# A change to a kernel

A Trainium2 kernel in raw Bass. Each change is traced through the code before it is run; then its result is given, and at the end why.

## The inputs

From the reference program:

~~~python
D_MODEL = 2048
BATCH = 1
SEQ = 256
DEPTH = 1
HEAD_DIM = 64
NSA_WIDTH = D_MODEL // 2
NSA_HEADS = NSA_WIDTH // HEAD_DIM
NSA_KV_HEADS = NSA_HEADS // 4
NSA_KV_WIDTH = NSA_KV_HEADS * HEAD_DIM
CMP_BLOCK = 32
CMP_STRIDE = 16
CMP_HIDDEN = 4 * HEAD_DIM
SEL_BLOCK = 64
SEL_TOPK = 16
WINDOW = 512
Q_BLOCK = 128
SEL_FORCE = 1.0e4
MLSTM_WIDTH = D_MODEL // 4
MLSTM_HEADS = 4
MLSTM_HEAD_DIM = MLSTM_WIDTH // MLSTM_HEADS
MLSTM_CHUNK = 64
MLSTM_CONV = 4
CONV_CHANNELS = D_MODEL // 4
CONV_WIDTH = 31
MIX_WIDTH = NSA_WIDTH + MLSTM_WIDTH + CONV_CHANNELS
IN_SPLITS = (NSA_WIDTH, NSA_KV_WIDTH, NSA_KV_WIDTH, NSA_KV_WIDTH, NSA_KV_WIDTH, NSA_KV_WIDTH, NSA_KV_WIDTH, 3 * NSA_HEADS, MLSTM_WIDTH, MLSTM_WIDTH, MLSTM_WIDTH, MLSTM_WIDTH, MLSTM_HEADS, MLSTM_HEADS, 2 * CONV_CHANNELS)
IN_WIDTH = sum(IN_SPLITS)
N_GROUPS = 4
EXPERTS_PER_GROUP = 8
N_EXPERTS = N_GROUPS * EXPERTS_PER_GROUP
EXPERT_HIDDEN = D_MODEL // 4
TOP_K_INNER = 2
MOE_BLOCK = 128
NORM_EPS = 1e-6
~~~

The reference program's inputs, by name, type and shape:

~~~text
x: float32 [1, 256, 2048]
attn_norm_g: float32 [1, 2048]
w_in: float32 [1, 2048, 5688]
cmp_pos_k: float32 [1, 32, 64]
cmp_w1_k: float32 [1, 2048, 256]
cmp_w2_k: float32 [1, 256, 64]
cmp_pos_v: float32 [1, 32, 64]
cmp_w1_v: float32 [1, 2048, 256]
cmp_w2_v: float32 [1, 256, 64]
nsa_out_g: float32 [1, 1024]
mlstm_conv_w: float32 [1, 4, 1024]
mlstm_conv_b: float32 [1, 1024]
mlstm_i_bias: float32 [1, 4]
mlstm_f_bias: float32 [1, 4]
mlstm_out_g: float32 [1, 512]
conv_w: float32 [1, 31, 512]
conv_b: float32 [1, 512]
conv_ln_g: float32 [1, 512]
conv_ln_b: float32 [1, 512]
w_out: float32 [1, 2048, 2048]
ffn_norm_g: float32 [1, 2048]
router_w_group: float32 [1, 2048, 4]
router_b_group: float32 [1, 4]
router_w_expert: float32 [1, 2048, 32]
router_b_expert: float32 [1, 4, 8]
expert_w_gate: float32 [1, 32, 2048, 512]
expert_w_up: float32 [1, 32, 2048, 512]
expert_w_down: float32 [1, 32, 512, 2048]
final_norm_g: float32 [2048]
~~~

## The kernel

This version passes the check below. Parts that the changes do not touch are left out, as marked.

~~~python
from contextlib import ExitStack
import concourse.bass as bass
import numpy as np
from concourse import mybir
F32 = mybir.dt.float32
I32 = mybir.dt.int32
ALU = mybir.AluOpType
ACT = mybir.ActivationFunctionType
AX = mybir.AxisListType.X
P = 128
T = 256
TT = T // P
D = 2048
DK = D // P
DH = 64
HEADS, GROUPS, HPG = 16, 4, 4
CMP_N, CMP_J = 15, 16
# ... lines 18 to 24 left out
RING = 6
CHUNKS = 6
BLOCKS = 9
KINDS = {"fixed": [32, 32], "twin": [128], "pair": [64, 64], "mixed": [64, 32, 32], "small": [32] * 4}
GROUP_ORDER = ["fixed", "small", "mixed", "twin", "small", "mixed", "mixed", "mixed", "mixed", "mixed", "mixed"]
QUADS = [KINDS[kind] for kind in GROUP_ORDER]
# ... lines 31 to 39 left out
def ranks():
    wide, small = 1, 1 + sum(w == 64 for q in range(1, len(QUADS)) if GROUP_ORDER[q] != "twin" for w in QUADS[q])
    for s in range(NV):
        if s < STATIC:
            yield E - STATIC + s
        elif s == TWIN:
            yield 0
        elif WIDTH_AT[s] == 64:
            yield wide
            wide += 1
        else:
            yield small
            small += 1
# ... lines 53 to 58 left out
def scatters_at(s):
# ... lines 60 to 63 left out
    if q == twin + 1:
        put_off = [(q % 2, t, cols) for t in range(TT) for cols in (1, 0)]
        late = [((q - 1) % 2, t, cols) for t in range(TT) for cols in (1, 0)]
        return [put_off, late[0:2], late[2:4], []][i]
    if q == len(QUADS) - 1:
        ahead = [((0, 1), (0, 0)), ((1, 1), (1, 0)), ()][i]
        return [((q - 1) % 2, t, cols) for t, cols in ahead]
    todo = {2: [((0, 1), (0, 0)), ((1, 1), (1, 0))], 3: [((0, 1), (0, 0)), ((1, 1),), ((1, 0),)],
            4: [((0, 1),), ((1, 1),), ((0, 0),), ((1, 0),)]}[len(QUADS[q])][i]
    return [((q - 1) % 2, t, cols) for t, cols in todo]
ADDS = [(s, *g) for s in range(NV) for g in scatters_at(s)]
EARLY = len(ADDS)
ADDS += [(NV - 1, (len(QUADS) - 1) % 2, t, cols) for t in range(TT) for cols in (1, 0)]
# ... lines 77 to 90 left out
def added_by(n, cols):
    return max([m for m in range(n) if ADDS[m][3] == cols], default=-1) + 1
def added_by_part(n, t, cols):
    return [m for m in range(n) if ADDS[m][2:] == (t, cols)]
# ... lines 95 to 99 left out
WIDTH = dict(q=1024, kc=256, vc=256, ks=256, vs=256, kw=256, vw=256, gate=48, mq=512, mk=512, mv=512, mo=512,
             mi=4, mf=4, ca=512, cg=512)
COL = dict(zip(WIDTH, np.cumsum([0] + list(WIDTH.values()))[:-1].tolist()))
SMALL = WIDTH["gate"] + WIDTH["mi"] + WIDTH["mf"]
SLABS = ["cg0", "cg1", "ca0", "ca1", "mq0", "mq1", "mk0", "mk1", "small", "kc0", "vc0", "ks0", "kw0",
         "w1k", "w1v", "vs0", "q0", "q1", "q2", "q3", "vw0", "mv0", "mv1", "mo0", "mo1"]
def projection_units():
# ... lines 107 to 113 stand in the diff
                units.append((n, part, "hidden", 0, 0))
        elif part == "q":
            if s % 2:
                units += [(n, part, "heads", s // 2, i) for i in range(HPG)]
        else:
            units += [(n, part, "columns", s, i) for i in range(2)]
    return units
UNITS = projection_units()
# ... lines 122 to 129 left out
LATE = units_before("mv")
# ... lines 131 to 138 left out
SPARE, ASIDE, RESULTS, RESIDUAL = RING, RING + 1, RING + 2, RING + 3
TURN = [SPARE, 3, 4, 0, 5, 1, 2]
SLOT_OF = TURN[0:5] + [RESULTS] + TURN[5:7] + [ASIDE, RESIDUAL]
# ... lines 142 to 145 left out
    return max([h for h in range(g) if SLOT_OF[h] == SLOT_OF[g]], default=None)
PAR = {}
_at = 0
for _name, _n in (("nsa_g", 8), ("ml_g", 4), ("mconv_w", 32), ("mconv_b", 8), ("conv_b", 4),
                  ("ln_g", 4), ("ln_b", 4), ("pos_k", 16), ("pos_v", 16)):
    PAR[_name] = _at
    _at += _n
PAR_ROWS = _at
# ... lines 154 to 163 stand in the diff
STEPS = [(0, 1), (1, 1), (0, 0), (1, 0)]
BLOCKS_OF = [[(br, k) for k in range(t + 1) for br in range(2)] + [(2, 0)] for p, t in STEPS]
PAIRS_BY = [sum(len(b) for b in BLOCKS_OF[:s]) for s in range(len(STEPS) + 1)]
TILES_BY = [sum(2 * HPG * (t + 1) for p, t in STEPS[:s]) for s in range(len(STEPS) + 1)]
LATE_STEPS = (len(UNITS) - LATE) * DK
SLOPES = [2.0 ** (-8.0 * (h + 1) / HEADS) for h in range(HEADS)]
def build(nc, x, attn_norm_g, w_in, cmp_pos_k, cmp_w1_k, cmp_w2_k, cmp_pos_v, cmp_w1_v, cmp_w2_v, nsa_out_g,
          mlstm_conv_w, mlstm_conv_b, mlstm_i_bias, mlstm_f_bias, mlstm_out_g, conv_w, conv_b, conv_ln_g,
          conv_ln_b, w_out, ffn_norm_g, router_w_group, router_b_group, router_w_expert, router_b_expert,
          expert_w_gate, expert_w_up, expert_w_down, final_norm_g, out):
    with ExitStack() as ctx:
# ... lines 175 to 179 left out
        ring = sb("ring", [P, RING, DK, 256])
        x1 = sb("x1", [P, TT, D])
        spare = sb("spare", [P, DK * 256])
        ident = sb("ident", [P, P])
        ones = sb("ones", [P, P])
        upto = sb("upto", [P, P])
        before = sb("before", [P, P])
        small_c = sb("small_c", [P, 8])
        EPS_C, LN_EPS_C, ONE_C, ZERO_C = (small_c[:, i:i + 1] for i in range(4))
# ... lines 189 to 193 left out
        ffn_gk = sb("ffn_gk", [P, DK])
        ssq = sb("ssq", [P, TT, 4])
        rout_b = sb("rout_b", [P, EG + E])
        roww = sb("roww", [P, DK, EG + E])
# ... lines 198 to 200 left out
        mix = mb("mix", [P, DK, T])
# ... lines 202 to 205 left out
        hT = mb("hT", [P, DK, T])
# ... lines 207 to 211 left out
        gates = mb("gates", [P, TT, SMALL])
        fi_b = mb("fi_b", [P, 8])
        attn_gc = mb("attn_gc", [P, DK])
# ... lines 215 to 221 left out
        dist_c = mb("dist_c", [P, TT, 16])
        av_ln = vals[:, 1, 1, 0:P]
        av_hd = mb("av_hd", [P, P])
        ml = mb("ml", [P, 12, TT, ML_H])
        gmb = mb("gmb", [P, ML_H, 3, P])
        prow, trow = gmb[:, 0, 0, :], gmb[:, 0, 1, :]
        kcv = gmb[:, :, :, :].rearrange("p a b c -> p (a b c)")[:, 0:1024].rearrange("p (a b) -> p a b", a=4)
# ... lines 229 to 234 stand in the diff
        att = spare[:, :]
        cin = att[:, 0:CT * 286].rearrange("p (c t) -> p c t", c=CT)
        m_in = att[:, 1152:1152 + 8 * 259].rearrange("p (c t) -> p c t", c=8)
        blk = att[:, 1152:1152 + 2 * CMP_J * 60].rearrange("p (b j n) -> p b j n", b=2, j=CMP_J)
        sc = [tile.rearrange("p (g h b k) -> p g h b k", g=2, h=HPG, b=2)
              for tile in (att[:, :], x1[:, :, :].rearrange("p t d -> p (t d)"))]
        osq = hid[:, :]
# ... lines 242 to 244 left out
        XG = sb("XG", [P, 2, DK, P])
        xn = sb("xn", [P, TT, DK, P])
# ... lines 247 to 299 left out
        const_step = sem("const_step")
        consts_ready = sem("consts_ready")
# ... lines 302 to 314 left out
        unit_done = sem("unit_done")
        unit_saved = sem("unit_saved")
# ... lines 317 to 322 left out
        act_step = sem("act_step")
# ... lines 324 to 456 left out
        for n in range(len(SLABS)):
            slot_total[n % RING] += 16
            slab_at.append(slot_total[n % RING])
        out_at = []
        for first, _ in OUT_SLOTS:
            slot_total[first] += 16 * OUT_DMAS
            out_at.append(slot_total[first])
        @block.sync
        def _(sp):
# ... lines 466 to 475 left out
            for n, name in enumerate(SLABS):
                if n == 0:
                    continue
                if n >= RING:
                    sp.wait_ge(unit_done, units_through(n - RING))
                dst = ring[:, n % RING, :, :]
                if name == "small":
                    gate = COL["gate"]
                    ig = COL["mi"]
                    sp.dma_start(dst[:, :, 0:48], w_in_v[:, :, gate:gate + 48]).then_inc(small_loaded, 16)
                    sp.dma_start(dst[:, :, 48:56], w_in_v[:, :, ig:ig + 8]).then_inc(w_loaded[n % RING], 16)
                elif name in w1_v:
                    sp.dma_start(dst, w1_v[name]).then_inc(w_loaded[n % RING], 16)
                else:
                    c = COL[name[:-1]] + 256 * int(name[-1])
                    sp.dma_start(dst, w_in_v[:, :, c:c + 256]).then_inc(w_loaded[n % RING], 16)
            def load_chunk(e, n, c):
# ... lines 493 to 496 left out
                for dst, src in chunk_parts(e, c, SLOT_OF[g]):
                    sp.dma_start(dst, src).then_inc(e_loaded[SLOT_OF[g]], 16)
            def load_last_down(e, half):
# ... lines 500 to 503 left out
                dst = whole(SLOT_OF[g]).rearrange("p (j n) -> p j n", j=4)
                if half == 0:
                    sp.dma_start(dst, src).then_inc(e_loaded[SLOT_OF[g]], 16)
                    return
                sp.dma_start(dst[:, 0:2, :], src[:, 0:2, :]).then_inc(e_loaded[SLOT_OF[g]], 16)
                sp.dma_start(dst[:, 2:4, :], src[:, 2:4, :]).then_inc(last_loaded, 16)
            def load_half(c, half):
                slot = SLOT_OF[CHUNKS + c]
                src = (gate_v, up_v)[c % 2][E - STATIC + 1:E - STATIC + 2, c // 2].rearrange("e p n -> (e p) n")
                dst = aside_halves[half] if slot == ASIDE else whole(slot)[:, 2048 * half:2048 * half + 2048]
                sp.dma_start(dst, src[:, 2048 * half:2048 * half + 2048]).then_inc(e_loaded[slot], 16)
            last_use = {n % RING: units_through(n) for n in range(len(SLABS))}
            for m, pair in enumerate(OUT_SLOTS):
# ... lines 517 to 523 left out
                for half, s in enumerate(pair):
                    cols = slice(512 * m + 256 * half, 512 * m + 256 * half + 256)
                    for p in range(2):
                        for g in range(2):
                            sp.dma_start(ring[64 * g:64 * g + 64, s, 4 * p:4 * p + 4, :],
                                         wo_heads[p, g, :, :, cols]).then_inc(w_loaded[pair[0]], 16)
                    sp.dma_start(ring[:, s, 8:16, :], wo_rest[:, :, cols]).then_inc(w_loaded[pair[0]], 16)
# ... lines 531 to 550 left out
            def overflow():
                sp.wait_ge(blocks_ready, 3)
                wanted = sp.value_load(blk_i[0:1, 3 * BLOCKS:3 * BLOCKS + 1], min_val=0, max_val=BLOCKS)
                with sp.If(wanted > 0):
                    with sp.Fori(0, BLOCKS) as b:
                        with sp.If(wanted > b):
# ... lines 557 to 559 left out
                            for c in range(CHUNKS):
                                for dst, src in chunk_parts(bass.ds(e, 1), c, CHUNK_SLOT[c]):
                                    sp.dma_start(dst, src).then_inc(ov_loaded[c], 16)
# ... lines 563 to 584 left out
        def _(pool):
            done = [0]
            def step(ins):
                done[0] += 1
                ins.then_inc(const_step, 1)
                pool.wait_ge(const_step, done[0])
# ... lines 591 to 593 left out
            step(pool.memset(ident[:, :], 0.0))
            triangle(ident[:, :], 0, 1.0, -1, 1, ALU.not_equal)
# ... lines 596 to 598 left out
            pool.memset(hid[:, :], 0.0).then_inc(consts_ready, 1)
# ... lines 600 to 616 left out
            for h in (0, 64):
                step(pool.memset(av_hd[h:h + 64, h:h + 64], 1.0 / DH))
            step(pool.iota(countdown[:, :], [[-1, E]], base=E, channel_multiplier=0,
                           allow_small_or_imprecise_dtypes=True))
            step(pool.iota(slot_id[:, :], [[1, SLOTS]], base=0, channel_multiplier=0,
                           allow_small_or_imprecise_dtypes=True))
            step(pool.iota(row_id[:, :], [[0, 1]], base=0, channel_multiplier=1,
# ... lines 624 to 629 stand in the diff
            step(pool.memset(fold, 0.0))
            for r in (0, 64):
                copy = pool.tensor_copy(fold[r:r + EG + E, :], ident[r:r + EG + E, r:r + EG + E])
                if r == 0:
                    step(copy)
                else:
                    copy.then_inc(fold_ready, 1)
# ... lines 637 to 660 left out
            for h in range(2):
                pool.tensor_tensor(fold4[:, 32 * h:32 * h + 32], ident[:, 64 * h:64 * h + 32],
                                   ident[:, 64 * h + 32:64 * h + 64], ALU.add).then_inc(slots_ready, 1)
        @block.tensor
        def _(pe):
# ... lines 666 to 669 left out
            def turn_input(f, t):
                for k in (2 * f, 2 * f + 1):
                    mm = pe.transpose(PS[:, 2 + f % 6, (k % 2) * T + t * P:(k % 2) * T + (t + 1) * P],
                                      x1[:, t, k * P:(k + 1) * P], ident[:, :])
                if t == TT - 1:
                    mm.then_inc(h_turned, 1)
            pe.wait_ge(consts_ready, 1)
            pe.wait_ge(gain_first, 16)
            pe.transpose(PS[:, 1, 0:DK], trow[0:DK, :], ident[0:DK, 0:DK]).then_inc(gain_turned, 1)
# ... lines 679 to 682 left out
            def first_products(k):
# ... lines 684 to 686 left out
                for u in range(2):
                    mm = pe.matmul(PS[:, unit_bank(u), 0:T], ring[:, 0, k, u * P:(u + 1) * P], hT[:, k, :],
                                   start=(k == 0), stop=(k == DK - 1))
                    if k == DK - 1:
# ... lines 691 to 693 left out
            for k in range(DK):
# ... lines 695 to 705 left out
                if k < DK - 1:
                    mm.then_inc(first_used, 1)
            def turn_params():
# ... lines 709 to 711 left out
                pe.transpose(PS[:, 6, 0:PAR_ROWS], prow[0:PAR_ROWS, :], ident[0:PAR_ROWS, 0:PAR_ROWS])
                pe.transpose(PS[:, 7, 0:TAP_ROWS], trow[0:TAP_ROWS, :], ident[0:TAP_ROWS, 0:TAP_ROWS])\
# ... lines 714 to 719 left out
            def forget_sum():
                pe.wait_ge(forget_step, 4)
                pe.wait_ge(consts_ready, 2)
# ... lines 723 to 726 left out
            def ln_mean():
# ... lines 728 to 732 left out
            def ln_square():
# ... lines 734 to 753 left out
            def mlstm_turn():
                pe.wait_ge(cmp_saved, 1)
                for h in range(ML_H):
                    pe.wait_ge(s_ready, h + 1)
                    for i in range(3):
                        mm = pe.transpose(PS[:, 4 + h, i * P:(i + 1) * P], gmb[:, h, i, :], ident[:, :])
                    mm.then_inc(s_turned, 1)
            @piece
            def mlstm_values():
                pe.wait_ge(unit_saved, units_with("mv"))
                pe.wait_ge(biased, TILES_BY[-1])
                for h in range(ML_H):
                    pe.wait_ge(sT_ready, h + 1)
                    v, b, c = slice(h * ML_D, (h + 1) * ML_D), 2 + h // 2, h % 2 * T
                    pe.matmul(PS[:, b, c:c + P], gmb[:, h, 0, :], mv[:, 0, v], start=True, stop=True)
                    pe.matmul(PS[:, b, c + P:c + T], gmb[:, h, 1, :], mv[:, 0, v], start=True, stop=False)
                    pe.matmul(PS[:, b, c + P:c + T], gmb[:, h, 2, :], mv[:, 1, v], start=False, stop=True)\
                        .then_inc(num_done, 1)
            @piece
            def mlstm_columns():
                pe.wait_ge(hm_norm, 1)
                for h in range(ML_H):
                    for t in range(TT):
                        c = h % 2 * T + t * P
                        mm = pe.transpose(PS[:, 2 + h // 2, c:c + P], mo[:, t, h * ML_D:(h + 1) * ML_D], ident[:, :])
                    mm.then_inc(hm_turned, 1)
            @piece
            def hidden_columns():
                pe.wait_ge(unit_saved, units_with("w1v"))
                pe.wait_ge(s_ready, ML_H)
                for k in range(2):
                    mm = pe.transpose(PS[:, 4, k * P:(k + 1) * P], hid[:, k * P:(k + 1) * P], ident[:, :])
# ... lines 786 to 793 left out
                        pe.matmul(PS[half:half + 64, 5, 0:60], w2[:, 0, k, :], hT2[:, k, 0:60],
                                  start=(k == 0), stop=(k == 1))
                for g in range(GROUPS):
                    for k in range(2):
                        mm = pe.matmul(PS[0:CMP_N, 6, g * DH:(g + 1) * DH],
                                       hT2[:, k, 64 + g * CMP_N:64 + (g + 1) * CMP_N], w2[:, 1, k, :],
                                       start=(k == 0), stop=(k == 1))
                mm.then_inc(cmp_done, 1)
# ... lines 802 to 809 stand in the diff
                    pe.wait_ge(blk_ready, 1)
                if u >= 4:
                    pe.wait_ge(unit_saved, u - 3 if u < LATE else max(u - 1, LATE))
                w = ring[:, n % RING, :, :]
                b = PS[:, unit_bank(u), :]
                for k in range(DK):
# ... lines 816 to 823 stand in the diff
                                           ring[:, n % RING - 1 + g, k, i * DH:(i + 1) * DH], hT[:, k, :],
                                           start=(k == 0), stop=(k == DK - 1))
                        continue
                    elif kind == "hidden":
                        for half in range(2):
                            mm = pe.matmul(b[64 * half:64 * half + 60, 0:256], blk[:, half, k, :],
                                           ring[:, (n - 1 + half) % RING, k, :], start=(k == 0), stop=(k == DK - 1))
                        continue
                    else:
                        dst, lhs, rhs = b[:, 0:T], w[:, k, i * P:(i + 1) * P], hT[:, k, :]
                    mm = pe.matmul(dst, lhs, rhs, start=(k == 0), stop=(k == DK - 1))
                mm.then_inc(unit_done, 1)
            for u in range(LATE):
# ... lines 837 to 840 left out
                for piece in BETWEEN_PE.get(u, []):
                    pieces[piece]()
            pe.wait_ge(unit_saved, LATE)
            pe.wait_ge(cmp_saved, 1)
            late, pairs = [0], [0]
            def late_step():
                u, k = LATE + late[0] // DK, late[0] % DK
                n, part, kind, s, i = UNITS[u]
                if k == 0:
                    pe.wait_ge(w_loaded[n % RING], slab_at[n])
                    pe.wait_ge(unit_saved, max(u - 1, LATE))
                mm = pe.matmul(PS[:, unit_bank(u), 0:256], hT[:, k, i * P:(i + 1) * P], ring[:, n % RING, k, :],
                               start=(k == 0), stop=(k == DK - 1))
                if k == DK - 1:
# ... lines 855 to 872 left out
            def turned(s, j):
                br, k = BLOCKS_OF[s][j]
                for g in range(2):
# ... lines 876 to 878 left out
                    for i in range(HPG):
                        if br < 2:
                            mm = pe.transpose(PS[:, 4 + g, i * P:(i + 1) * P],
                                              sc[s % 2][:, g, i, br, k * P:(k + 1) * P], ident[:, :])
                        else:
                            mm = pe.transpose(PS[0:16, 4 + g, i * P:(i + 1) * P], sc_c[:, s % 2, g, i, :],
                                              ident[:, :])
                    mm.then_inc(p_turned, 1)
            def weighted(s, j):
# ... lines 888 to 893 left out
                for g in range(2):
                    G, rhs = 2 * p + g, pT_of[n % 2][:, g, :]
                    lhs = vals[:, br, k, G * DH:(G + 1) * DH] if br < 2 else vcs[0:CMP_N, G, :]
                    mm = pe.matmul(PS[64 * g:64 * g + 64, 6 + s % 2, :], lhs, rhs if br < 2 else rhs[0:CMP_N],
# ... lines 898 to 956 left out
            pe.wait_ge(unit_saved, len(UNITS))
# ... lines 958 to 968 left out
            def turn_chunk(m, tokens=(1, 0)):
                pe.wait_ge(out_added, TT * (m + 1) if 0 in tokens else TT * m + 1)
                for f in range(2):
                    if m:
                        pe.wait_ge(xnT_ready, 2 * m + f - 1)
                    for j in (2 * f, 2 * f + 1):
                        for t in tokens:
                            mm = pe.transpose(PS[:, 2 + f, (j % 2) * T + t * P:(j % 2) * T + (t + 1) * P],
                                              x1[:, t, 512 * m + j:512 * (m + 1):4], ident[:, :])
                    if 0 in tokens:
                        mm.then_inc(xn_turned, 1)
            def route_chunk(m):
                pe.wait_ge(xnT_ready, 2 * (m + 1))
                for k in range(4 * m, 4 * m + 4):
                    r = 64 * (k % 2)
                    mm = pe.matmul(PS[r:r + EG + E, 0, 0:T], roww[:, k, :], xnT[:, k - 4 * m, :],
                                   start=(k < 2), stop=(k >= DK - 2))
# ... lines 986 to 1030 left out
            def sort_turn():
                pe.wait_ge(wgt_ready, 1)
                for j, table in enumerate((rank, wgt)):
                    for t in range(TT):
                        mm = pe.transpose(PS[0:E, 5, (2 * j + t) * P:(2 * j + t + 1) * P], table[:, t, :], ident[:, :])
# ... lines 1036 to 1068 left out
            def gate_up_small(c, part, column, slots):
                last = []
                for pair in (0, 2):
                    for u in range(2):
# ... lines 1073 to 1077 left out
                        last.append(mm)
                return last[2:4]
            def hidden_turn(width=SLOTS):
                for k in range(4):
                    h = Hs[:, 256 * (k // 2) + k % 2:256 * (k // 2 + 1):2]
                    if width == 32:
                        mm = pe.matmul(PS[:, 1, k * P:k * P + 64], h, fold4[:, :], start=True, stop=True)
                        continue
                    mm = pe.transpose(PS[:, 1, k * P:(k + 1) * P], h, ident[:, :])
# ... lines 1087 to 1120 left out
            def scatter(n, blocks=(0, 1)):
                at, buf, t, cols = ADDS[n]
                if 0 in blocks:
# ... lines 1124 to 1126 left out
                    if added_by(n, cols):
                        pe.wait_ge(sc_added, added_by(n, cols))
# ... lines 1129 to 1322 left out
            def overflow():
                wanted = pe.value_load(blk_i[0:1, 3 * BLOCKS:3 * BLOCKS + 1], min_val=0, max_val=BLOCKS)
                with pe.If(wanted > 0):
                    with pe.Fori(0, BLOCKS) as b:
                        with pe.If(wanted > b):
# ... lines 1328 to 1341 left out
                            for t in range(TT):
                                if t == 0:
                                    pe.wait_ge(ov_act, b * OV_ACT + 7)
                                mm = pe.transpose(PS[:, 6, t * P:(t + 1) * P], selw[:, t, 0:P], ident[:, :])
# ... lines 1346 to 1361 left out
                            for i in range(4):
                                t, cols = i // 2, i % 2
                                if i >= 2:
                                    pe.wait_ge(ov_dve, b * OV_DVE + i)
                                for c in range(2):
                                    mm = pe.matmul(PS[:, OV_BANK[i] + c, :], SW[0:SLOTS, OV_BUF, t * P:(t + 1) * P],
                                                   Y2[0:SLOTS, OV_BUF, (2 * cols + c) * 512:(2 * cols + c + 1) * 512],
# ... lines 1369 to 1375 left out
            for s in range(NV):
                if s == STATIC:
                    pe.wait_ge(blocks_ready, 3)
                if s == NV - 1:
                    last_expert(s)
                    continue
                gates_of(s)
                if s == 0:
# ... lines 1384 to 1390 left out
                    continue
                if s == FIRST[1] - 1:
# ... lines 1393 to 1399 left out
                    continue
# ... lines 1401 to 1408 left out
        def _(act):
            def load_rows(dst, src, done=par_loaded):
                act.dma_start(dst, src).then_inc(done, 16)
            def at(name, n):
                return prow[PAR[name]:PAR[name] + n, :]
            load_rows(trow[0:DK, :], attn_norm_g[0].rearrange("(k p) -> k p", p=P), gain_first)
            act_n = [0]
            def step(ins):
                act_n[0] += 1
                ins.then_inc(act_step, 1)
                act.wait_ge(act_step, act_n[0])
            act.wait_ge(consts_ready, 1)
            step(act.activation(st[:, 2:3], EPS_C, ACT.Sqrt, bias=ZERO_C))
            for t in range(TT):
                act.wait_ge(x_loaded[t], 16)
                step(act.activation(hn[:, t, :], x1[:, t, :], ACT.Square, bias=ZERO_C, accum_out=st[:, t:t + 1]))
            act.activation(st[:, 2:4], st[:, 0:2], ACT.Sqrt, bias=EPS_C, scale=1.0 / D).then_inc(rstd_step, 1)
            act.wait_ge(gain_ready, 1)
            for k in range(DK):
                if k // 2 % 2:
                    act.wait_ge(h_turned, k // 2 + 1)
                    ins = act.activation(hT[:, k, :], PS[:, 2 + (k // 2) % 6, (k % 2) * T:(k % 2 + 1) * T], ACT.Copy,
# ... lines 1431 to 1462 left out
            def conv_silu():
                act.wait_ge(mconv_step, 8 * ML_TAPS)
                act.activation(mqk, mqk, ACT.Silu, bias=ZERO_C).then_inc(mconv_out, 1)
            @piece
            def forget_logs():
                act.wait_ge(forget_step, 1)
                act.activation(ml[:, 1, :, :], ml[:, 0, :, :], ACT.Exp, bias=ZERO_C).then_inc(forget_step, 1)
                act.wait_ge(forget_step, 2)
                act.activation(ml[:, 2, :, :], ml[:, 1, :, :], ACT.Ln, bias=ONE_C).then_inc(forget_step, 1)
            @piece
            def ln_std():
                act.wait_ge(ln_step, 3)
                act.activation(pT[:, 0, 0:T], PS[:, 6, 0:T], ACT.Sqrt, bias=LN_EPS_C).then_inc(ln_step, 1)
            @piece
            def conv_result():
                act.wait_ge(ln_step, 5)
                for c in range(CT):
                    act.activation(cacc[:, c, :], cacc[:, c, :], ACT.Silu, bias=par[:, PAR["ln_b"] + c:PAR["ln_b"] + c + 1],
                                   scale=par[:, PAR["ln_g"] + c:PAR["ln_g"] + c + 1]).then_inc(conv_out, 1)
            @piece
            def decays():
                act.wait_ge(gm_ready, 1)
                for h in range(ML_H):
                    act.activation(gmb[:, h, 0, :], gmb[:, h, 0, :], ACT.Exp, bias=ml[:, 7, 0, h:h + 1])\
                        .then_inc(decay_ready, 1)
                    act.activation(gmb[:, h, 1:3, :], gmb[:, h, 1:3, :], ACT.Exp, bias=ml[:, 7, 1, h:h + 1])\
                        .then_inc(decay_ready, 1)
                act.activation(ml[:, 8, :, :], ml[:, 9, :, :], ACT.Exp, bias=ZERO_C).then_inc(decay_ready, 1)
            @piece
            def mlstm_saves():
                act.wait_ge(den_ready, 1)
                for h in range(ML_H):
                    act.wait_ge(s_turned, h + 1)
                    act.activation(gmb[:, h, :, :], PS[:, 4 + h, 0:3 * P].rearrange("p (a b) -> p a b", a=3), ACT.Copy)\
                        .then_inc(sT_ready, 1)
            @piece
            def mlstm_root():
                act.wait_ge(hm_sq, 1)
                act.activation(ml[:, 11, :, :], ml[:, 10, :, :], ACT.Sqrt, bias=EPS_C, scale=1.0 / ML_D)\
                    .then_inc(hm_root, 1)
            @piece
            def mlstm_result():
                for h in range(ML_H):
                    act.wait_ge(hm_turned, 2 * (h // 2) + 2)
                    act.activation(mix[:, 8 + h, :], PS[:, 2 + h // 2, h % 2 * T:h % 2 * T + T], ACT.Copy,
                                   scale=par[:, PAR["ml_g"] + h:PAR["ml_g"] + h + 1]).then_inc(hm_out, 1)
            @piece
            def hidden_save():
                act.wait_ge(hid_turned, 1)
                act.activation(hid[:, 256:512], PS[:, 4, 0:256], ACT.Copy).then_inc(hidT_ready, 1)
            @piece
            def compressed_save():
                act.wait_ge(cmp_done, 1)
                for half in range(2):
                    src = PS[64 * half:64 * half + 64, 5, 0:60].rearrange("d (p g n) -> d p g n", p=2, g=2)
                    step(act.activation(keys[64 * half:64 * half + 64, :, 0:CMP_N], src[:, :, half, :], ACT.Copy))
                act.activation(vcs[0:CMP_N, :, :], PS[0:CMP_N, 6, 0:256].rearrange("n (g d) -> n g d", g=GROUPS),
                               ACT.Copy).then_inc(cmp_saved, 1)
            def save_unit(u):
                n, part, kind, s, i = UNITS[u]
                b = PS[:, unit_bank(u), 0:256]
                f, scale, c = ACT.Copy, 1.0, 2 * s + i
                if part == "cg":
                    dst, f = cgs[:, c, :], ACT.Sigmoid
                elif part == "ca":
# ... lines 1528 to 1537 stand in the diff
                    dst = mo[:, i, s * 256:(s + 1) * 256]
                elif part in ("kc", "vc"):
                    dst = kcv[:, i + 2 * (part == "vc"), :]
                elif part in ("ks", "kw"):
                    c0 = 16 + P * (part == "kw")
                    dst = keys[:, i, c0:c0 + 384].rearrange("d (t k) -> d t k", k=P)[:, ::2, :]
                    b = b.rearrange("d (t k) -> d t k", t=TT)
                elif part in ("vs", "vw"):
                    dst = vals[:, int(part == "vw"), i, :]
                elif part == "q":
                    dst, scale = nsa_q[:, 4 * s + i, :], DH ** -0.5
                else:
                    step(act.activation(hid[0:60, 0:256], b[0:60], ACT.Silu, bias=ZERO_C[0:60]))
                    dst, b, f = hid[64:124, 0:256], b[64:124], ACT.Silu
                if f == ACT.Copy:
                    return act.activation(dst, b, f, scale=scale)
                return act.activation(dst, b, f, bias=ZERO_C[0:b.shape[0]] if part != "w1v" else small_c[64:124, 3:4])
            for u in range(LATE):
# ... lines 1556 to 1558 left out
                save_unit(u).then_inc(unit_saved, 1)
                for name in BETWEEN_ACT.get(u, []):
                    pieces[name]()
            late = [LATE]
            def late_saves(n):
                for u in range(late[0], late[0] + n):
                    act.wait_ge(unit_done, u + 1)
                    save_unit(u).then_inc(unit_saved, 1)
                late[0] += n
            def exponents(s, saves):
                p, t = STEPS[s]
                u, w = s % 2, P * (t + 1)
                for i in range(HPG):
                    act.wait_ge(max_ready, HPG * s + i + 1)
                    for g in range(2):
                        for br in range(2):
                            x_ = sc[u][:, g, i, br, 0:w]
                            e = act.activation(x_, x_, ACT.Exp, bias=rs[:, u, 0, g, i, 1 + br:2 + br],
# ... lines 1577 to 1581 left out
                act.activation(sc_c[:, u, :, :, :], sc_c[:, u, :, :, :], ACT.Exp, bias=ZERO_C).then_inc(cmp_exp, 1)
            def turned_saves(s, j):
# ... lines 1584 to 1586 left out
                for g in range(2):
# ... lines 1588 to 1590 left out
                    act.activation(pT_of[n % 2][0:rows, g, :], PS[0:rows, 4 + g, :], ACT.Copy).then_inc(pT_ready, 1)
            def head_saves(s):
                p, t = STEPS[s]
                act.wait_ge(pv_done, PAIRS_BY[s + 1])
                act.activation(mix[:, 4 * p:4 * p + 4, t * P:(t + 1) * P],
                               PS[:, 6 + s % 2, :].rearrange("d (i q) -> d i q", i=HPG), ACT.Copy).then_inc(o_saved, 1)
# ... lines 1597 to 1604 left out
            def head_root(s):
                act.wait_ge(oms_done, s + 1)
                act.activation(PS[:, 6 + s % 2, :], PS[:, 6 + s % 2, :], ACT.Sqrt, bias=EPS_C).then_inc(oroot, 1)
# ... lines 1608 to 1618 left out
            act.wait_ge(unit_saved, len(UNITS))
            act.activation(mo[:, :, :], mo[:, :, :], ACT.Sigmoid, bias=ZERO_C).then_inc(mo_gated, 1)
# ... lines 1621 to 1626 left out
            def copy_chunk(m):
                for f in range(2 * m, 2 * m + 2):
# ... lines 1629 to 1631 left out
                    act.activation(xnT[:, 2 * (f % 2):2 * (f % 2) + 2, :], PS[:, 2 + f % 2, :].rearrange("p (k n) -> p k n", k=2),
                                   ACT.Copy).then_inc(xnT_ready, 1)
            for v in range(4 * TT):
# ... lines 1635 to 1643 left out
                act.activation(Hs[:, :], x1[:, t, m * 512:(m + 1) * 512], ACT.Square,
                               bias=ZERO_C, accum_out=ssq[:, t, m:m + 1]).then_inc(ffn_ssq, 1)
            act.wait_ge(ffn_summed, 1)
            act.activation(st[:, 8:10], st[:, 6:8], ACT.Sqrt, bias=EPS_C, scale=1.0 / D).then_inc(ffn_root, 1)
# ... lines 1648 to 1650 left out
            act.activation(lg_t[64:64 + EG + E, :], PS[64:64 + EG + E, 0, 0:T], ACT.Copy).then_inc(logits_saved, 1)
            act.wait_ge(router_loaded, 16 * ROUTER_DMAS)
            act.wait_ge(route_max, 1)
            act.activation(rt[:, 10, :], rt[:, 9, :], ACT.Exp, bias=ZERO_C).then_inc(route_exp, 1)
            act.activation(ro[:, 7, :, 0:EG], ro[:, 6, :, 0:EG], ACT.Exp, bias=ZERO_C).then_inc(route_exp, 1)
            def save_gather(q, f):
                rows = rows_of_group(q)
                for i in range(2):
                    k = 2 * f + i
                    ins = act.activation(XG[:, q % 2, k, 0:rows], PS[:, 6 + f % 2, P * i:P * i + rows], ACT.Copy,
                                         scale=ffn_gk[:, k:k + 1])
                ins.then_inc(g_saved, 1)
            def save_overflow(f):
                for i in range(2):
                    k = 2 * f + i
                    ins = act.activation(XG[:, 0, k, 0:SLOTS], PS[:, 6 + f % 2, 2 * P * i:2 * P * i + SLOTS], ACT.Copy,
# ... lines 1667 to 1669 left out
            def hidden(s):
                act.wait_ge(w_used[3], s + 1)
                act.activation(Hs[:, :], PS[:, 0, :], ACT.Copy).then_inc(h_saved, 1)
            def twin_gated():
                act.wait_ge(w_used[2], TWIN + 1)
                act.activation(Hs[:, :], PS[:, 0, :], ACT.Silu, bias=ZERO_C).then_inc(silu_done, 1)
            def gated(s):
# ... lines 1677 to 1679 left out
                act.activation(sg[:, :, 0:WIDTH_AT[s]], HT[:, :, 0:WIDTH_AT[s]], ACT.Silu, bias=ZERO_C)\
                    .then_inc(silu_done, 1)
            def last_result(half):
# ... lines 1683 to 1685 left out
                act.activation(last_y[0:64, :], PS[0:64, 2 + half, :], ACT.Copy).then_inc(y_saved_a, 1)
            def result(s):
                act.wait_ge(w_used[5], s + 1)
                buf, r = place_of(s)
                if s == TWIN:
                    act.activation(Y2[:, buf, 0:1024], PS[:, 0:2, :].rearrange("p a b -> p (a b)"), ACT.Copy)\
                        .then_inc(y_saved_a, 1)
                    return
                if WIDTH_AT[s] == 32:
                    for b in range(2):
                        mm = act.activation(Y2[r:r + 32, buf, 512 * b:512 * b + 512], PS[32 * b:32 * b + 32, 2, :], ACT.Copy)
                    mm.then_inc(y_saved_a, 1)
                    return
                act.activation(Y2[r:r + WIDTH_AT[s], buf, 0:1024],
                               PS[0:WIDTH_AT[s], 2:4, :].rearrange("p a b -> p (a b)"), ACT.Copy).then_inc(y_saved_a, 1)
            def weights(q):
                act.wait_ge(sw_filled, q + 1)
                rows = rows_of_group(q)
                act.activation(SW[0:rows, q % 2, :], PS[0:rows, 6, 0:T], ACT.Copy).then_inc(sw_saved, 1)
# ... lines 1705 to 1708 left out
            def overflow():
                act.wait_ge(blocks_ready, 3)
                wanted = act.value_load(blk_i[0:1, 3 * BLOCKS:3 * BLOCKS + 1], min_val=0, max_val=BLOCKS)
                with act.If(wanted > 0):
                    with act.Fori(0, BLOCKS) as b:
                        with act.If(wanted > b):
# ... lines 1715 to 1718 left out
                            act.activation(SW[0:64, OV_BUF, :], PS[0:64, 6, 0:T], ACT.Copy).then_inc(ov_act, 1)
                            act.wait_ge(ov_pe, b * OV_PE + 10)
                            act.activation(Hs[:, :], PS[:, 0, :], ACT.Copy).then_inc(ov_act, 1)
                            act.wait_ge(ov_pe, b * OV_PE + 11)
                            act.activation(sg[:, :, :], HT[:, :, 0:SLOTS], ACT.Silu, bias=ZERO_C).then_inc(ov_act, 1)
                            act.wait_ge(ov_pe, b * OV_PE + 12)
                            for half in range(2):
                                act.activation(Y2[0:64, OV_BUF, 1024 * half:1024 * (half + 1)],
                                               PS[64 * half:64 * half + 64, 2:4, :].rearrange("p a b -> p (a b)"),
                                               ACT.Copy).then_inc(ov_act, 1)
# ... lines 1729 to 1732 left out
            for s in range(NV):
# ... lines 1734 to 1738 left out
                if s == TWIN:
# ... lines 1740 to 1744 left out
                    continue
                hidden(s)
                if s == FIRST[1] - 1:
# ... lines 1748 to 1752 left out
                    continue
# ... lines 1754 to 1759 left out
                elif last and not GATHER_LATE[q]:
                    gathered(q + 1)
                if s == NV - 1:
                    last_result(0)
                    continue
# ... lines 1765 to 1767 left out
                if s == NV - 2:
                    act.wait_ge(sw_filled, len(QUADS) + 1)
                    act.activation(last_sw, PS[:, 6, 0:T], ACT.Copy).then_inc(sw_saved, 1)
                if last and GATHER_LATE[q]:
                    gathered(q + 1)
            step(act.activation(st[:, 12:13], EPS_C, ACT.Sqrt, bias=ZERO_C))
            square = XG[:, :, :, :].rearrange("p a k n -> p (a k n)")
            def last_square(n, src, total):
                act.activation(square[:, 1024 * n:1024 * (n + 1)], src, ACT.Square, bias=ZERO_C, accum_out=total)\
                    .then_inc(fin_ssq, 1)
            def last_root(t):
                act.wait_ge(fin_ssq, 3 + t)
                act.wait_ge(fin_sum, 1)
                act.activation(st[:, 12 + t:13 + t], ssq[:, t, 1:2], ACT.Sqrt, bias=st[:, 10 + t:11 + t], scale=1.0 / D)\
# ... lines 1782 to 1795 left out
            act.activation(x1[:, 1, 0:1024], x1[:, 1, 0:1024], ACT.Copy, scale=st[:, 15:16]).then_inc(fin_scaled, 1)
        @block.vector
        def _(dve):
            dve_n = [0]
            def step(ins):
                dve_n[0] += 1
                ins.then_inc(dve_step, 1)
                dve.wait_ge(dve_step, dve_n[0])
# ... lines 1804 to 1812 left out
            dve.tensor_copy(attn_gc[:, :], PS[:, 1, 0:DK]).then_inc(gain_ready, 1)
# ... lines 1814 to 1826 left out
            for k in range(DK):
# ... lines 1828 to 1831 left out
                dve.tensor_tensor(hT[:, k, :], hT[:, k, :], rstd_b, ALU.mult).then_inc(hT_normed, 1)
# ... lines 1833 to 1839 left out
            dve.wait_ge(unit_saved, units_with("ca"))
            dve.wait_ge(consts_ready, 2)
# ... lines 1842 to 1864 left out
            dve.wait_ge(unit_saved, units_with("small"))
# ... lines 1866 to 1871 left out
            dve.wait_ge(unit_saved, units_with("mk"))
# ... lines 1873 to 1883 left out
            dve.tensor_tensor(cacc, cacc, pT[:, 0:1, 0:T].broadcast_to([P, CT, T]), ALU.mult).then_inc(ln_step, 1)
# ... lines 1885 to 1897 left out
            dve.wait_ge(unit_saved, units_with("vc"))
# ... lines 1899 to 2066 left out
            dve.tensor_tensor(roww[:, :, :], roww[:, :, :],
                              ffn_gc[:, :, :].rearrange("p c j -> p (c j)").unsqueeze(2)
                              .broadcast_to([P, DK, EG + E]), ALU.mult).then_inc(roww_ready, 1)
# ... lines 2070 to 2157 left out
            def add_scattered(n):
                at, buf, t, cols = ADDS[n]
# ... lines 2160 to 2382 left out
def kernel(**inputs):
# ... lines 2384 to 2389 left out
    for name in _INS:
        a = _np.ascontiguousarray(inputs[name])
        arrays[f"in_{name}_dram"] = a
        args.append(nc.dram_tensor(f"in_{name}_dram", a.shape, _mybir.dt.from_np(a.dtype), kind="ExternalInput").ap())
    for i, (shape, dtype) in enumerate(_OUTS):
        dt = _mybir.dt.from_np(_np.dtype(dtype))
        args.append(nc.dram_tensor(f"out_{i}_dram", shape, dt, kind="ExternalOutput").ap())
# ... lines 2397 to 2400 left out
~~~

## The check

Each version is built for the chip and then run in the instruction-level simulator with its race detector on. The run must end, and the outputs must be finite and agree with the reference within bounds. A version can fail by a data race, a semaphore race, a deadlock, NaN or inf, wrong values, a read of memory that it has not written, or a refusal by the build. The simulator fills memory that was never written with NaN and refuses most reads of bytes that still belong to an earlier tile. The race detector takes semaphore waits and drains, with what follows from them, as order. Queue order serves between TensorE's matmuls and transposes, except in the row-tile case below; on another engine it does not order a compute instruction's write after an earlier compute instruction's read, whatever the distance. It also counts as data races, when nothing orders them, two engines on one PSUM bank and 32-partition quadrant, reads included; two matmuls from different row tiles of one tiling mode into one bank and quadrant; and two Pool instructions in which different Q7 cores both read or both write the same 16 partitions, the cores being counted from each operand's start partition. A wait on an engine's compute instruction covers its earlier compute instructions. Most reads of SBUF or PSUM bytes last written under another tensor's name are refused, padding included.

## Change 1, to the kernel above

~~~diff
--- before.py
+++ after.py
@@ -107,7 +107,11 @@
     units = []
     for n, name in enumerate(SLABS):
         part, s = (name, 0) if name in ("small", "w1k", "w1v") else (name[:-1], int(name[-1]))
-        if part in ("small", "mv", "mo", "vs", "vw"):
+        if part == "small":
+            units.append((n, part, "halves", s, 0))
+        elif part == "kc":
+            units += [(n, part, "columns", s, 0), (n - 1, "small", "folded", 0, 0), (n, part, "columns", s, 1)]
+        elif part in ("mv", "mo", "vs", "vw"):
             units += [(n, part, "rows", s, t) for t in range(TT)]
         elif part in ("w1k", "w1v"):
             if part == "w1v":
@@ -154,10 +158,10 @@
 TAP_ROWS = TAPS * CT
 def after(part, n):
     return units_before(part) + n
-BETWEEN_PE = {after("kc", 1): ["forget_sum", "ln_mean"], after("vc", 1): ["ln_square"],
+BETWEEN_PE = {after("kc", 2): ["forget_sum", "ln_mean"], after("vc", 1): ["ln_square"],
               after("ks", 1): ["spread_gates"], after("vs", 0): ["mlstm_scores"],
               after("q", 1): ["hidden_columns"], after("q", 5): ["compressed"], after("vw", 0): ["mlstm_turn"]}
-BETWEEN_ACT = {after("small", 1): ["forget_logs"], after("vc", 1): ["ln_std", "conv_silu"],
+BETWEEN_ACT = {after("small", 2): ["forget_logs"], after("vc", 1): ["ln_std", "conv_silu"],
                after("kw", 0): ["conv_result"], after("vs", 0): ["decays"], after("q", 1): ["hidden_save"],
                after("q", 5): ["compressed_save"], after("vw", 0): ["mlstm_saves"]}
 KEYS = 16 + 2 * 256
@@ -229,6 +233,7 @@
         mv = mb("mv", [P, TT, 512])
         mo = mb("mo", [P, TT, 512])
         pT = mb("pT", [P, 2, 512])
+        small_t, small_f = pT[:, 1, 0:T], pT[:, 1, T:T + SMALL]
         pT_odd = mix[:, 8:12, :].rearrange("p a b -> p (a b)").rearrange("p (g n) -> p g n", g=2)
         pT_of = [pT[:, :, :], pT_odd]
         hid = mb("hid", [P, 512])
@@ -624,6 +629,10 @@
                            allow_small_or_imprecise_dtypes=True))
             step(pool.memset(keys[:, :, CMP_N:16], 0.0))
             step(pool.memset(cin[:, :, 0:TAPS - 1], 0.0))
+            step(pool.memset(small_t[32:64, :], 0.0))
+            step(pool.memset(small_f, 0.0))
+            for r in (0, 64):
+                step(pool.tensor_copy(small_f[r:r + SMALL, :], ident[r:r + SMALL, r:r + SMALL]))
             pool.memset(m_in[:, :, 0:ML_TAPS - 1], 0.0).then_inc(consts_ready, 1)
             pool.wait_ge(out_done, TT)
             step(pool.memset(lg_t, 0.0))
@@ -802,8 +811,11 @@
             def project(u):
                 n, part, kind, s, i = UNITS[u]
                 pe.wait_ge(w_loaded[n % RING], slab_at[n])
-                if part == "small":
+                if kind == "halves":
                     pe.wait_ge(small_loaded, 16)
+                if kind == "folded":
+                    pe.wait_ge(consts_ready, 2)
+                    pe.wait_ge(unit_saved, u - 1)
                 if part in ("q", "w1v"):
                     pe.wait_ge(w_loaded[(n - 1) % RING], slab_at[n - 1])
                 if kind == "hidden":
@@ -816,8 +828,16 @@
                     if u == 2:
                         pe.wait_ge(hT_normed, k + 1)
                     if kind == "rows":
-                        cols = SMALL if part == "small" else 256
-                        dst, lhs, rhs = b[:, 0:cols], hT[:, k, i * P:(i + 1) * P], w[:, k, 0:cols]
+                        dst, lhs, rhs = b[:, 0:256], hT[:, k, i * P:(i + 1) * P], w[:, k, 0:256]
+                    elif kind == "halves":
+                        r = 64 * (k % 2)
+                        mm = pe.matmul(b[r:r + SMALL, 0:T], w[:, k, 0:SMALL], hT[:, k, :], start=(k < 2), stop=(k >= DK - 2))
+                        continue
+                    elif kind == "folded":
+                        if k < TT:
+                            mm = pe.matmul(b[:, 64 * k:64 * k + SMALL], small_t[0:64 + SMALL, k * P:(k + 1) * P],
+                                           small_f[0:64 + SMALL, :], start=True, stop=True)
+                        continue
                     elif kind == "heads":
                         for g in range(2):
                             mm = pe.matmul(b[64 * g:64 * g + 64, 0:T],
@@ -1528,10 +1548,13 @@
                     dst = cin[:, c, TAPS - 1:]
                 elif part in ("mq", "mk"):
                     dst = m_in[:, c + 4 * (part == "mk"), ML_TAPS - 1:]
-                elif part == "small":
-                    b = b[:, 0:SMALL]
-                    step(act.activation(gates[:, i, 0:48], b[:, 0:48], ACT.Sigmoid, bias=ZERO_C))
-                    return act.activation(gates[:, i, 48:56], b[:, 48:56], ACT.Copy)
+                elif kind == "halves":
+                    step(act.activation(small_t[0:SMALL, :], b[0:SMALL, :], ACT.Copy))
+                    return act.activation(small_t[64:64 + SMALL, :], b[64:64 + SMALL, :], ACT.Copy)
+                elif kind == "folded":
+                    b = b[:, 0:128].rearrange("p (t n) -> p t n", t=TT)
+                    step(act.activation(gates[:, :, 0:48], b[:, :, 0:48], ACT.Sigmoid, bias=ZERO_C))
+                    return act.activation(gates[:, :, 48:56], b[:, :, 48:56], ACT.Copy)
                 elif part == "mv":
                     dst = mv[:, i, s * 256:(s + 1) * 256]
                 elif part == "mo":
~~~

### Trace

1. Hunks in order.
 - `projection_units`: "small" becomes one "halves" unit. "kc" emits column 0, then `(n - 1, "small", "folded", 0, 0)`, then column 1.
 - `BETWEEN_PE` and `BETWEEN_ACT`: `after("kc", 2)` and `after("small", 2)`.
 - New views: `small_t` is `pT[:, 1, 0:256]`, `small_f` is `pT[:, 1, 256:312]`.
 - Pool: memset of `small_t[32:64, :]`, memset of `small_f`, two copies from `ident`, before the second `consts_ready` increment.
 - PE `project`: new waits on `small_loaded`, `consts_ready` and `unit_saved`, and two new matmul forms in bank `unit_bank(u)`.
 - ACT `save_unit`: "halves" writes `small_t`, "folded" writes `gates`.

2. Unit numbers. cg holds 0-3, ca 4-7, mq 8-11, mk 12-15. Halves is 16, kc column 0 is 17, folded is 18, kc column 1 is 19, and vc starts at 20. The total is unchanged, because small had two units before. With `units_before` as a first index, `after("kc", 2)` = 19, the same unit as the old 18 + 1, and `after("small", 2)` = 18, the folded unit. `units_with` and `units_before` are in left-out lines. If `units_with("small")` is last index plus one, it gives 19 and the vector queue starts after the folded save. If it counts differently, that cannot be seen here.

3. Does slab bookkeeping survive a unit of slab 8 after a unit of slab 9? Folded reads no ring bytes. Slab 8 sits in slot 2 and its only ring reader is unit 16. Whether `units_through(8)` is 18 or 19, unit 16 is done before slab 14 overwrites slot 2. Folded's `pe.wait_ge(w_loaded[n % RING], slab_at[n])` asks for 32 on slot 2, already observed at unit 16. No cycle: folded needs nothing loaded later.

4. Halves matmuls. k = 0: `r` = 0, output partitions 0-55, columns 0-255, `start` true. k = 1: `r` = 64, partitions 64-119, `start` true. k = 8: `r` = 0, accumulates. k = 15: `r` = 64, `stop` true. Could the second `start` clear the first sum? The Trainium skill's PSUM page says a first matmul clears only the quadrants it writes in that bank; 0-55 is quadrants 0 and 1, 64-119 is 2 and 3. The sums are independent. All contract over 128 rows, so there are no differing row tiles. `mm` carries `unit_done`, and matmuls complete in order.

5. Folded arithmetic. `small_f` rows 0-55 and 64-119 become identity, and rows 56-63 stay zero. `small_t[0:120]` rows 0-55 and 64-119 come from the halves save, and rows 56-63 from the memset of 32-63. All 120 rows are written, so no NaN arises if order holds. k = 0 writes columns 0-55, k = 1 writes columns 64-119; k = 2 to 15 issue nothing. The second `start` clears bits, not data, and nothing later accumulates. ACT reads `b[:, 0:128]` as two rows of 64 and takes 0:48 and 48:56, all written. The shapes match `gates[:, :, 0:48]` and `gates[:, :, 48:56]`.

6. Does PE see finished operands at unit 18? `pe.wait_ge(unit_saved, u - 1)` is 17, so unit 16's save has finished. Its first half-copy is inside `step`, and the second carries `unit_saved`. `pe.wait_ge(consts_ready, 2)` covers Pool's memsets and copies, each stepped before the increment. The reads are ordered on both sides.

7. Now the write side. Pool writes `step(pool.memset(small_t[32:64, :], 0.0))`. ACT at unit 16 writes `step(act.activation(small_t[0:SMALL, :], b[0:SMALL, :], ACT.Copy))`, partitions 0-55. Partitions 32-55 are written by both. What orders ACT after Pool? The only printed consts wait of ACT is `act.wait_ge(consts_ready, 1)`, given by the `hid` memset. The `small_t` memset is issued later and is covered only by the second increment.

8. Could the order arrive through another engine? ACT's save of unit 16 follows PE's unit 16. PE at that point has waited `unit_saved` 13, slot loads, `small_loaded` and `consts_ready` 1. PE's printed waits for `consts_ready` 2 are at folded (18) and in `forget_sum` (19), both after ACT's write. The vector queue waits `consts_ready` 2 after `units_with("ca")`, but ACT's first printed waits on its conv work are `forget_logs` at unit 18 and `conv_silu` at 21. `BETWEEN_PE` and `BETWEEN_ACT` have no entry before 18. Hence no printed path orders the two writes. Lines 1431-1462 and 1556-1558 on ACT, and 709-711 on PE, are left out; a wait there could close it, but none is shown.

9. Consequence if Pool were late: its zeros would wipe rows 32-55 of the first half. In practice the memset is early, so values would likely be right, but a detector that goes by waits sees two unordered writes by different engines.

10. Other users of `pT`. `ln_std` writes `pT[:, 0, 0:T]`, disjoint from index 1. `turned_saves` writes `pT[:, 1]` later on ACT; folded's save has by then used its product, with PE's reads done. Bank reuse: unit 20 waits `unit_saved` 17, so unit 16's save has finished if banks repeat every four; `unit_bank` itself is left out.

11. Operand rules. The new Pool starts are partitions 32, 0 and 64, and Pool touches SBUF only. ACT reads PSUM at partitions 0 and 64. Sizes fit one bank. Nothing illegal is seen.

12. Weighing. Arithmetic, counters and PE order hold in the printed lines. The one open fault is the Pool memset of `small_t[32:64]` against ACT's copy into `small_t[0:56]`, where the needed second `consts_ready` is awaited by PE but not by ACT. Hidden ACT waits and `units_with` leave doubt. The forecast is a data race on those bytes.

Verdict before the run: it fails with a data race (chance of passing: 33 in 100).

### Result

The version failed with a data race.

~~~text
RaceCondition: Single-core race (core 0)
WRITE(pT) without proper synchronization with prior op WRITE(pT) which is Pool instruction #37, but this WRITE is only synchronized with Pool instructions through #13.
Prior Instruction I-1209 :  PL Memset wait:S[const_step]>=30 out=[dt.float32@pT_set+33280:[[1024, 32], [1, 256]]] mode=Const constant=0  update:S[const_step]++1
Current Instruction I-6341 : ACT Activation wait:S[unit_done]>=17 out=[dt.float32@pT_set+512:[[1024, 56], [1, 256]]] in=[dt.float32@PS_set:[[4096, 56], [1, 256]], 0, 1, 0] func=ActivationFunctionType.Copy  update:S[act_step]++1
~~~

## Trying a fix

Step 7 found this fault. The prior write, Pool #37, is `small_t[32:64, :]`; the current one, ACT I-6341, is the 56-partition copy, synchronized only through Pool #13. ACT needs the second `consts_ready` before unit 16's first copy; waiting there leaves its earlier saves alone.

~~~diff
--- before.py
+++ after.py
@@ -1550,4 +1550,5 @@
                     dst = m_in[:, c + 4 * (part == "mk"), ML_TAPS - 1:]
                 elif kind == "halves":
+                    act.wait_ge(consts_ready, 2)
                     step(act.activation(small_t[0:SMALL, :], b[0:SMALL, :], ACT.Copy))
                     return act.activation(small_t[64:64 + SMALL, :], b[64:64 + SMALL, :], ACT.Copy)
~~~

The second `consts_ready` increment follows the stepped memset, so ACT's copy is now ordered after Pool's zeros. No count changes. A deadlock is unlikely: the vector queue already awaits the same value after the ca units, and no printed Pool wait before that increment needs unit 16. The remaining risk is a fault hidden so far, in the left-out `units_with` or in left-out users of `pT`. A pass is more likely than not. Chance of passing: 77 in 100.

The patched version passed the check.

The pass confirms that ACT's wait removes the race and that this order does not deadlock; the patched version was not run on a chip. It cures the fault and keeps the whole change, giving up ACT's freedom to start the "halves" save before Pool's fills end. The same wait on PE before the "halves" matmuls could serve, through `unit_done`. The forecast's doubts over left-out lines did not come true under the check.

## Why change 1 failed

The deciding rule, from the check and the message, is that only semaphore waits and drains, with what follows from them, order two engines' writes. PE's wait at "folded" orders its reads after both writes and says nothing of which write came last. The Trainium skill's architecture page calls unsynchronised access by independent engines a real hazard: a late memset on a chip would zero rows 32 to 55 before the fold reads them. Whether Pool is ever that late was not run. The printed lines before the change show no Pool write to `pT`, and the "small" save went straight to `gates`.

The trace in hindsight. Steps 7 and 8 decided it, and both hold: the overlap of partitions 32 to 55, and no path from Pool's memset to ACT's copy. One detail of step 1 is false: the wait on `small_loaded` is not new, since the diff only changes its condition from `part == "small"` to `kind == "halves"`. One detail of step 8 is loose: `forget_logs` waits on `forget_step`, not on conv work such as `mconv_step`; at unit 18 it comes too late either way. Steps 2, 8 and 10 leaned on left-out lines (`units_with`, ACT and PE waits, `unit_bank`). The failing run settles the doubt of step 8: no hidden wait ordered the pair. The patched version adds one wait and passes, so the unit order, counts and bank reuse of steps 2, 3 and 10 are sound under the check.

To carry over. When a change lets one engine pre-fill a buffer that a second engine overwrites and a third reads, check that the second engine's write is itself ordered after the fill; the reader's wait does not order the two writes.
